# Tail of the kernel: last FFN down-projection product, final RMS norm and output stores

A Trainium2 kernel in raw Bass, reviewed for correctness before it was run.

## The reference

~~~python
import math
import jax, jax.numpy as jnp
from jax import lax
import numpy as np
D_MODEL = 2048
BATCH = 1
SEQ = 256
DEPTH = 1
N_MEM = 256
D_MIX = D_MODEL
RET_WIDTH = D_MIX // 2
LRU_WIDTH = D_MIX - RET_WIDTH
RET_HEADS = 4
RET_HEAD_DIM = RET_WIDTH // RET_HEADS
RET_CHUNK = 128
ROPE_BASE = 10000.0
LRU_BLOCKS = 8
LRU_BLOCK_DIM = LRU_WIDTH // LRU_BLOCKS
LRU_CONV = 4
LRU_C = 8.0
XA_HEADS = 4
XA_HEAD_DIM = D_MODEL // XA_HEADS
D_FF = 5632
FFN_CONV = 3
EPS = 1e-6
IN_COLS = 4 * RET_WIDTH + 2 * LRU_WIDTH
kernel_name = 'hymba_retention_rglru_block'
def rms_norm(x, g):
    xf = x.astype(jnp.float32)
    y = xf * lax.rsqrt(jnp.mean(xf * xf, axis=-1, keepdims=True) + EPS)
    return (y * g.astype(jnp.float32)).astype(x.dtype)
def causal_dwconv(x, w, b):
    K, C = w.shape
    y = lax.conv_general_dilated(x, w[:, None, :].astype(x.dtype), window_strides=(1,),
                                 padding=((K - 1, 0),), dimension_numbers=('NWC', 'WIO', 'NWC'),
                                 feature_group_count=C)
    return y + b.astype(x.dtype)
def rotary(t, pos):
    half = t.shape[-1] // 2
    inv = ROPE_BASE ** (-jnp.arange(half, dtype=jnp.float32) / half)
    ang = pos.astype(jnp.float32)[..., None] * inv
    cos = jnp.cos(ang)[:, :, None, :]
    sin = jnp.sin(ang)[:, :, None, :]
    t1, t2 = t[..., :half], t[..., half:]
    return jnp.concatenate([t1 * cos - t2 * sin, t1 * sin + t2 * cos], axis=-1)
def retention(q, k, v):
    B, S, H, Dk = q.shape
    Dv = v.shape[-1]
    C = RET_CHUNK
    N = S // C
    log_g = jnp.log(1.0 - 2.0 ** (-5.0 - jnp.arange(H, dtype=jnp.float32)))
    idx = jnp.arange(C, dtype=jnp.float32)
    diff = idx[:, None] - idx[None, :]
    intra = jnp.where(diff >= 0, jnp.exp(log_g[:, None, None] * jnp.maximum(diff, 0.0)), 0.0)
    q_dec = jnp.exp(log_g[:, None] * (idx + 1.0))[None, :, :, None]
    k_dec = jnp.exp(log_g[:, None] * (C - 1.0 - idx))[None, :, :, None]
    chunk_dec = jnp.exp(log_g * C)[None, :, None, None]
    def to_chunks(t):
        return t.reshape(B, N, C, H, t.shape[-1]).transpose(1, 0, 3, 2, 4)
    def step(state, qkv):
        qc, kc, vc = qkv
        s = jnp.einsum('bhid,bhjd->bhij', qc, kc) * intra
        inner = jnp.einsum('bhij,bhje->bhie', s, vc)
        cross = jnp.einsum('bhid,bhde->bhie', qc * q_dec, state)
        state = state * chunk_dec + jnp.einsum('bhjd,bhje->bhde', kc * k_dec, vc)
        return state, inner + cross
    state0 = jnp.zeros((B, H, Dk, Dv), jnp.float32)
    _, out = lax.scan(step, state0, (to_chunks(q), to_chunks(k), to_chunks(v)))
    return out.transpose(1, 0, 3, 2, 4).reshape(B, S, H, Dv)
def rg_lru(u, w_a, b_a, w_x, b_x, lam):
    B, S, W = u.shape
    uf = u.astype(jnp.float32)
    ub = uf.reshape(B, S, LRU_BLOCKS, LRU_BLOCK_DIM)
    r = jax.nn.sigmoid(jnp.einsum('bsnc,ncd->bsnd', ub, w_a.astype(jnp.float32)) + b_a.astype(jnp.float32)).reshape(B, S, W)
    i = jax.nn.sigmoid(jnp.einsum('bsnc,ncd->bsnd', ub, w_x.astype(jnp.float32)) + b_x.astype(jnp.float32)).reshape(B, S, W)
    log_a = LRU_C * r * jax.nn.log_sigmoid(lam.astype(jnp.float32))
    a = jnp.exp(log_a)
    b = jnp.sqrt(-jnp.expm1(2.0 * log_a)) * (i * uf)
    def combine(lhs, rhs):
        a1, b1 = lhs
        a2, b2 = rhs
        return a1 * a2, a2 * b1 + b2
    _, h = lax.associative_scan(combine, (a, b), axis=1)
    return h.astype(u.dtype)
def hybrid_mixer(xn, pos, w_in, ret_g, conv_w, conv_b, w_a, b_a, w_x, b_x, lam, w_out):
    B, S, _ = xn.shape
    h = xn @ w_in
    R, L = RET_WIDTH, LRU_WIDTH
    q, k, v, g, u, y = jnp.split(h, [R, 2 * R, 3 * R, 4 * R, 4 * R + L], axis=-1)
    shp = (B, S, RET_HEADS, RET_HEAD_DIM)
    rq = rotary(q.reshape(shp).astype(jnp.float32), pos)
    rk = rotary(k.reshape(shp).astype(jnp.float32), pos) * (RET_HEAD_DIM ** -0.5)
    rv = v.reshape(shp).astype(jnp.float32)
    ret = retention(rq, rk, rv)
    ret = ret * lax.rsqrt(jnp.mean(ret * ret, axis=-1, keepdims=True) + EPS)
    ret = (ret.reshape(B, S, R) * ret_g.astype(jnp.float32) * jax.nn.silu(g.astype(jnp.float32))).astype(xn.dtype)
    uc = causal_dwconv(u, conv_w, conv_b)
    lru = rg_lru(uc, w_a, b_a, w_x, b_x, lam) * jax.nn.gelu(y)
    return jnp.concatenate([ret, lru], axis=-1) @ w_out
def cross_attend(xn, memn, wq, wk, wv, wo):
    B, S, _ = xn.shape
    M = memn.shape[1]
    q = (xn @ wq).reshape(B, S, XA_HEADS, XA_HEAD_DIM)
    k = (memn @ wk).reshape(B, M, XA_HEADS, XA_HEAD_DIM)
    v = (memn @ wv).reshape(B, M, XA_HEADS, XA_HEAD_DIM)
    scores = jnp.einsum('bshd,bmhd->bhsm', q, k).astype(jnp.float32) * (XA_HEAD_DIM ** -0.5)
    p = jax.nn.softmax(scores, axis=-1).astype(v.dtype)
    o = jnp.einsum('bhsm,bmhd->bshd', p, v).reshape(B, S, XA_HEADS * XA_HEAD_DIM)
    return o @ wo
def conv_ffn(xn, w_up, conv_w, conv_b, w_down):
    h = causal_dwconv(xn @ w_up, conv_w, conv_b)
    a, b = jnp.split(h, 2, axis=-1)
    return (jax.nn.silu(a) * b) @ w_down
def setup_inputs(seed: int = 0) -> dict:
    key = jax.random.key(seed)
    ks = jax.random.split(key, 28)
    f32 = jnp.float32
    def nrm(k, shape, fan_in):
        return jax.random.normal(k, shape, f32) * (fan_in ** -0.5)
    def gain(k, shape):
        return 1.0 + 0.02 * jax.random.normal(k, shape, f32)
    def bias(k, shape):
        return 0.01 * jax.random.normal(k, shape, f32)
    x = jax.random.normal(ks[0], (BATCH, SEQ, D_MODEL), f32)
    mem = jax.random.normal(ks[1], (BATCH, N_MEM, D_MODEL), f32)
    offset = jax.random.randint(ks[2], (BATCH, 1), 0, 4096, dtype=jnp.int32)
    positions = (offset + jnp.arange(SEQ, dtype=jnp.int32)[None, :]).astype(jnp.int32)
    u = jax.random.uniform(ks[12], (DEPTH, LRU_WIDTH), f32, minval=0.9, maxval=0.999)
    a0 = u ** (1.0 / LRU_C)
    rg_lambda = jnp.log(a0) - jnp.log1p(-a0)
    return {
        'x': x,
        'mem': mem,
        'positions': positions,
        'norm1_g': gain(ks[3], (DEPTH, D_MODEL)),
        'w_in': nrm(ks[4], (DEPTH, D_MODEL, IN_COLS), D_MODEL),
        'ret_g': gain(ks[5], (DEPTH, RET_WIDTH)),
        'rg_conv_w': nrm(ks[6], (DEPTH, LRU_CONV, LRU_WIDTH), LRU_CONV),
        'rg_conv_b': bias(ks[7], (DEPTH, LRU_WIDTH)),
        'rg_wa': nrm(ks[8], (DEPTH, LRU_BLOCKS, LRU_BLOCK_DIM, LRU_BLOCK_DIM), LRU_BLOCK_DIM),
        'rg_ba': bias(ks[9], (DEPTH, LRU_BLOCKS, LRU_BLOCK_DIM)),
        'rg_wx': nrm(ks[10], (DEPTH, LRU_BLOCKS, LRU_BLOCK_DIM, LRU_BLOCK_DIM), LRU_BLOCK_DIM),
        'rg_bx': bias(ks[11], (DEPTH, LRU_BLOCKS, LRU_BLOCK_DIM)),
        'rg_lambda': rg_lambda,
        'w_out': nrm(ks[13], (DEPTH, D_MIX, D_MODEL), D_MIX),
        'norm2_g': gain(ks[14], (DEPTH, D_MODEL)),
        'norm_mem_g': gain(ks[15], (DEPTH, D_MODEL)),
        'xa_wq': nrm(ks[16], (DEPTH, D_MODEL, D_MODEL), D_MODEL),
        'xa_wk': nrm(ks[17], (DEPTH, D_MODEL, D_MODEL), D_MODEL),
        'xa_wv': nrm(ks[18], (DEPTH, D_MODEL, D_MODEL), D_MODEL),
        'xa_wo': nrm(ks[19], (DEPTH, D_MODEL, D_MODEL), D_MODEL),
        'norm3_g': gain(ks[20], (DEPTH, D_MODEL)),
        'ffn_w_up': nrm(ks[21], (DEPTH, D_MODEL, 2 * D_FF), D_MODEL),
        'ffn_conv_w': nrm(ks[22], (DEPTH, FFN_CONV, 2 * D_FF), FFN_CONV),
        'ffn_conv_b': bias(ks[23], (DEPTH, 2 * D_FF)),
        'ffn_w_down': nrm(ks[24], (DEPTH, D_FF, D_MODEL), D_FF),
        'final_g': gain(ks[25], (D_MODEL,)),
    }
def reference(x, mem, positions, norm1_g, w_in, ret_g, rg_conv_w, rg_conv_b, rg_wa, rg_ba,
              rg_wx, rg_bx, rg_lambda, w_out, norm2_g, norm_mem_g, xa_wq, xa_wk, xa_wv, xa_wo,
              norm3_g, ffn_w_up, ffn_conv_w, ffn_conv_b, ffn_w_down, final_g):
    for l in range(DEPTH):
        x = x + hybrid_mixer(rms_norm(x, norm1_g[l]), positions, w_in[l], ret_g[l],
                             rg_conv_w[l], rg_conv_b[l], rg_wa[l], rg_ba[l], rg_wx[l], rg_bx[l],
                             rg_lambda[l], w_out[l])
        memn = rms_norm(mem, norm_mem_g[l])
        x = x + cross_attend(rms_norm(x, norm2_g[l]), memn, xa_wq[l], xa_wk[l], xa_wv[l], xa_wo[l])
        x = x + conv_ffn(rms_norm(x, norm3_g[l]), ffn_w_up[l], ffn_conv_w[l], ffn_conv_b[l], ffn_w_down[l])
    return rms_norm(x, final_g)
_drawn_inputs = setup_inputs
def setup_inputs(seed=0):
    import zlib
    import numpy as np
    out = dict(_drawn_inputs(seed))
    spreads = {}
    factors = {'norm1_g': 3.171,
     'ret_g': 6.429,
     'rg_conv_b': 3.195,
     'rg_ba': 8.0,
     'rg_bx': 8.0,
     'norm2_g': 8.0,
     'norm_mem_g': 8.0,
     'norm3_g': 12.353,
     'ffn_conv_b': 24.126,
     'final_g': 7.406}
    for name, (base, spread) in spreads.items():
        noise = np.random.default_rng([zlib.crc32(name.encode()), seed]).standard_normal(out[name].shape)
        drawn = base * np.exp(spread * noise) if base else spread * noise
        out[name] = __import__('jax').numpy.asarray(drawn.astype(out[name].dtype))
    for name, factor in factors.items():
        out[name] = (out[name] * factor).astype(out[name].dtype)
    return out
~~~

## The kernel before

This version passed the check below.

Parts that the change does not touch are left out, as marked.

~~~python
from contextlib import ExitStack
import numpy as np
import concourse.bass as bass
from concourse import mybir
F32 = mybir.dt.float32
F32R = mybir.dt.float32r
I32 = mybir.dt.int32
ALU = mybir.AluOpType
ACT = mybir.ActivationFunctionType
AX_X = mybir.AxisListType.X
ds = bass.ds
P = 128
D = 2048
T = 256
TT = T // P
KT = D // P
R = 1024
RH = 4
RD = R // RH
LB = 8
XH = 4
XD = D // XH
FF = 5632
EPS = 1e-6
NF = FF // P
GF = 4
NG = NF // GF
CG = 512
NCG = D // CG
C_VM, C_KM = 0, 16
C_YU = C_KM + KT
C_V = C_YU + 16
C_H = C_V + 8
C_OP = C_H + 6 * RH
C_Q = C_OP + 16
C_XO = C_Q + KT
C_F = C_XO + 16
NC = C_F + 2 * NF + NF
W_YU, W_H, W_Q = 0, 16, 40
PAN = 1024
WIDE_ORDER = ((0, 0), (0, 1), (0, 2), (1, 0), (1, 1), (1, 2), (0, 3), (1, 3))
VM_ORDER = ((0, 0), (1, 0), (0, 1), (1, 1), (0, 2), (1, 2), (0, 3), (1, 3))
WARM = 9
MEM_PIECES = ((0, 1), (1, 2), (2, 4), (4, 8), (8, 12), (12, 16))
O_GM, O_G1, O_G2, O_G3 = 0, KT, 2 * KT, 3 * KT
O_RETG = 4 * KT
O_CW = O_RETG + R // P
O_CB = O_CW + 4 * LB
O_BA, O_BX, O_LAM = O_CB + LB, O_CB + 2 * LB, O_CB + 3 * LB
O_INV = O_LAM + LB
O_FC = O_INV + 1
NCOL = O_FC + 4 * 2 * NF
# ... lines 53 to 73 left out
def build(nc, stream, cols, xin, memin, xt_in, memt_in, first_in, pos, gates, decay, ident_in, gfin_in, out):
    with ExitStack() as ctx:
        def sb(name, shape, dt=F32):
            return ctx.enter_context(nc.sbuf_tensor(name, shape, dt))
        def sem(name):
            return ctx.enter_context(nc.semaphore(name))
# ... lines 80 to 83 left out
        with ExitStack() as lent:
            lent.enter_context(nc.sbuf_tensor("mix_low", [P, 12, 2, T], F32))
            q_rows = lent.enter_context(nc.sbuf_tensor("q_rows", [P, TT, XD], F32))
            q_blocks = lent.enter_context(nc.sbuf_tensor("q_blocks", [P, 4, 4, TT, 32], F32))
# ... lines 88 to 104 left out
        with ExitStack() as early:
            gel, dmask, scrg, scr, vbuf = (early.enter_context(nc.sbuf_tensor(n, shape, F32)) for n, shape in (
# ... lines 107 to 124 left out
        Q_BANKS = (4, 0, 4, 2)
# ... lines 126 to 129 left out
        ps = ctx.enter_context(nc.psum_tensor("ps", [P, 8, 512], F32))
# ... lines 131 to 173 left out
        def q_move(i, q):
            return (tmp[q * 32:(q + 1) * 32, 0:4, :].rearrange("p j (t i b) -> p j t i b", t=TT, i=4)[:, :, :, i, :],
                    q_blocks[i * 32:(i + 1) * 32, q])
        def mem_tile(f):
            return kT[:, f, :] if f else first_mem[:, KT:]
        def two(bank):
            return bank.rearrange("p (a b) -> p a b", a=2)
        block = ctx.enter_context(nc.Block())
        @block.sync
        def _(sp):
            def load_mem(r):
                k0, k1 = MEM_PIECES[r]
                sp.dma_start(kT[:, k0:k1, :], memt_in[:, k0:k1, :]).then_inc(mem_in[r], 16)
            def load_panel(s):
                sp.dma_start(raw[:, s, :], stream[s]).then_inc(raw_landed[s], 16)
            def load_halves(s, between=None):
                sp.dma_start(raw[:, s, :CG], stream[s, :, :CG]).then_inc(half_landed[s], 16)
                if between:
                    between()
                sp.dma_start(raw[:, s, CG:], stream[s, :, CG:]).then_inc(raw_landed[s], 16)
            load_halves(0, lambda: load_mem(1))
            load_mem(2)
            load_halves(1)
            load_panel(2)
            load_panel(3)
            load_mem(3)
            with sp.Fori(1, NC // 2) as m:
                for s in range(4):
                    sp.wait_ge(lo_done, 4 * m + (s - 3))
                    sp.dma_start(raw[:, s, :], stream[4 * m + s]).then_inc(raw_landed[s], 16)
            for tt in range(TT):
                for i, n in enumerate((0, 3, 2, 1)):
                    sp.wait_ge(out_ready[i % 2], 2 * tt + (i // 2 + 1))
                    sp.dma_start(out[tt * P:(tt + 1) * P, n * CG:(n + 1) * CG],
                                 zout[:, tt, n * CG:(n + 1) * CG]).then_inc(out_sem, 16)
            sp.wait_ge(out_sem, 16 * 4 * TT)
        @block.gpsimd
        def _(pool):
            nc.gpsimd.memset(ones[:], 1.0).then_inc(ones_set, 1)
            pool.wait_ge(raw_landed[1], 16)
            pool.dma_start(ident[:], ident_in).then_inc(ident_in_s, 16)
            pool.dma_start(scr[:, 2, :].bitcast(I32), pos).then_inc(pos_in, 16)
            pool.wait_ge(lru_lo, LB)
            pool.dma_start(xres[:], xin.rearrange("(t p) d -> p t d", p=P)).then_inc(xres_in, 16)
            pool.wait_ge(sc_done, XH)
            pool.dma_start(gfin, gfin_in).then_inc(gfin_sem, 16)
        @block.tensor
        def _(pe):
            def mm(o, l, r, start, stop):
                return nc.tensor.matmul(o, l, r, start=start, stop=stop, skip_group_check=True)
            def narrow(m, pr, lhs, at={}, pairs=0):
                acc = ps[:, 4 + pr, :]
                for s in range(2):
                    pe.wait_ge(lo_done, 4 * m + (2 * pr + s + 1))
                    kk = 8 * s
                    while kk < 8 * s + 8:
                        if kk in at:
                            pairs = at[kk]() or pairs
                        ks = range(kk, kk + 2 if pairs else kk + 1)
                        pairs = max(pairs - 1, 0)
                        for k in ks:
                            mm(acc, whi[:, 2 * pr + s, (k - 8 * s) * P:(k - 8 * s + 1) * P],
                               lhs[:, k].rearrange("p a b -> p (a b)"), k == 0, False)
                        for k in ks:
                            last = mm(acc[:, :T], wlo[:, 2 * pr + s, (k - 8 * s) * P:(k - 8 * s + 1) * P],
                                      lhs[:, k, 0, :], False, k == KT - 1)
                        kk += len(ks)
                    last.then_inc(panels_used, 1)
            def wide(m, pr, lhs, kts, banks, start, stop, mid=None, before=None):
                for s in range(2):
                    if not before:
                        pe.wait_ge(lo_done, 4 * m + (2 * pr + s + 1))
                    for k in range(2):
# ... lines 247 to 252 left out
                        for tt in range(TT):
# ... lines 254 to 258 left out
                            last = mm(o, x_lo, hi, False, end)
                    last.then_inc(panels_used, 1)
                    if s == 0 and mid:
                        mid()
            def row_of():
                pe.wait_ge(diag_ready, 1)
                for tt in range(TT):
                    last = mm(bankA[:, tt * P:(tt + 1) * P], ones[:], tmp[:, 6, tt * P:(tt + 1) * P], True, True)
                last.then_inc(row_done, 1)
            def norm_tr(g):
                pe.wait_ge(stage_ready, 2 * g + 2)
                for j in range(4):
# ... lines 271 to 276 left out
                    if j % 2:
                        last.then_inc(nt_tr, 1)
            def first_use(n, kt, s, k):
                pe.wait_ge(mt_lo, kt + 1)
                if k == 0:
                    pe.wait_ge(lo_done, 2 * n + s + 1)
            def opening(g):
                for kt in range(4):
# ... lines 285 to 298 left out
                    if kt % 2:
                        last.then_inc(panels_used, 1)
            pe.wait_ge(ones_set, 1)
            for i in range(WARM):
# ... lines 303 to 315 left out
            def gates_of(n1):
                pe.wait_ge(uc_ready, n1)
                pe.wait_ge(gw_in, 16 * n1)
                mm(bankA[:, :T], gw[:, :P], scr[:, 3, :], True, True)
                mm(bankA[:, T:], gw[:, P:], scr[:, 3, :], True, True).then_inc(gates_done, 1)
            pe.wait_ge(xt_lo, KT - 2)
            narrow(C_YU // 2, 0, xT, {KT - 2: lambda: wait_for(xt_lo, KT)})
# ... lines 323 to 329 left out
            def ret_scores(h):
# ... lines 331 to 333 left out
                for e in range(2):
                    last = mm(bankA[:, T:T + P], scr[:, 2 + e, P:], scr[:, e, P:], e == 0, e == 1)
                last.then_inc(s_done, 1)
            def ret_out(h):
                pe.wait_ge(sm_ready, 2 * h + 2)
# ... lines 339 to 341 left out
                mm(bankB[:, RD:], s0[:, P:2 * P], v0, True, False)
                mm(bankB[:, RD:], s0[:, 2 * P:3 * P], v1, False, True).then_inc(r_done, 1)
            def ret_tr(h1):
                pe.wait_ge(rn_ready, 2 * h1)
                for e in range(2):
                    for it in range(TT):
                        last = nc.tensor.transpose(bankA[:, e * T + it * P:e * T + (it + 1) * P],
                                                   scr[:, 6 + it, e * P:(e + 1) * P], ident[:])
                last.then_inc(t_done, 1)
            def head(h, tail):
                m = C_H // 2 + 3 * h
# ... lines 353 to 377 left out
            def scores(h1):
                pe.wait_ge(k_ready, h1)
                pe.wait_ge(qT_ready, h1)
                for tt in range(TT):
                    o, t = bankA[:, tt * T:(tt + 1) * T], slice(tt * P, (tt + 1) * P)
                    for f in range(4):
                        mm(o, q_hi[:, f, t], k_head[:, 0, f, :], f == 0, False)
                        mm(o, q_hi[:, f, t], k_head[:, 1, f, :], False, False)
                        last = mm(o, q_lo[:, f, t], k_head[:, 0, f, :], False, f == 3)
                last.then_inc(sc_done, 1)
            def probs_tr(h1):
                pe.wait_ge(pn_ready, 2 * h1)
                for mt in range(2):
                    for tt in range(TT):
                        last = nc.tensor.transpose(bankB[:, mt * T + tt * P:mt * T + (tt + 1) * P],
                                                   scr[:, tt, mt * P:(mt + 1) * P], ident[:])
                last.then_inc(pt_done, 1)
            def attend(h1):
                pe.wait_ge(pT_ready, h1)
                pe.wait_ge(v_ready, h1)
                for j in range(4):
                    o = (bankA, bankB)[j // 2][:, j % 2 * T:(j % 2 + 1) * T]
                    for mt in range(2):
# ... lines 401 to 403 left out
                        last = mm(o, v_lo, p_head[:, 0, mt, :], False, mt == 1)
                last.then_inc(pv_done, 1)
            for h in range(XH):
                for n in range(4):
# ... lines 408 to 416 left out
            for half in range(2):
                for n, (g, kp) in enumerate(WIDE_ORDER):
# ... lines 419 to 422 left out
                        mid = lambda: attend(XH - 1)
                    elif half == 0 and 2 <= n < 5:
                        mid = lambda: (scores, probs_tr, attend)[n - 2](XH)
                    elif n == 7 and half:
                        mid = lambda: norm_tr(6)
                    wide(C_XO // 2 + 4 * half + n // 2, n % 2, mixT, range(4 * kp, 4 * kp + 4), 2 * g, kp == 0, kp == 3, mid)
            def up_wide(m, half, first=False):
                for kp in range(4):
                    n = 4 * half + kp
                    if first:
                        pe.wait_ge(nt_lo, KT + 4 * kp + 4)
                    wide(m + n // 2, n % 2, xT, range(4 * kp, 4 * kp + 4), 4 + 2 * half, kp == 0, kp == 3,
                         (lambda: norm_tr(7)) if first and kp == 0 else None)
            def down(m, g, k0=0, groups=NCG):
                pe.wait_ge(down_ready, g)
                for n in range(groups):
                    wide(m + n // 2, n % 2, mixT, range(k0, k0 + GF), 2 * (n % 2), True, True)
            up_wide(C_F // 2, 0, True)
            up_wide(C_F // 2, 1)
            with pe.Fori(1, NG - 2) as g:
                m = C_F // 2 - 2 + 6 * g
                up_wide(m, 0)
                up_wide(m, 1)
                down(m + 4, g)
            for m in (NC // 2 - 14, NC // 2 - 10):
                up_wide(m, 0)
                up_wide(m, 1)
            down(NC // 2 - 6, NG - 2)
            down(NC // 2 - 4, NG - 1, GF)
            down(NC // 2 - 2, NG, 2 * GF, 2)
            for tt in range(TT):
                for n in range(2):
                    for k in range(GF):
                        if tt == 0 and k % 2 == 0:
                            pe.wait_ge(lo_done, 2 * NC - 4 + 2 * n + k // 2 + 1)
                        w = slice(k % 2 * CG, (k % 2 + 1) * CG)
                        hi, lo = whi[:, 2 * n + k // 2, w], wlo[:, 2 * n + k // 2, w]
                        x_hi, x_lo = (mixT[:, 2 * GF + k, j, tt * P:(tt + 1) * P] for j in range(2))
                        mm(ps[:, 2 * n + tt, :], x_hi, hi, k == 0, False)
                        mm(ps[:, 2 * n + tt, :], x_hi, lo, False, False)
                        last = mm(ps[:, 2 * n + tt, :], x_lo, hi, False, k == GF - 1)
                    last.then_inc(fin_prod, 1)
        @block.scalar
        def _(act):
            ch = Chain(act, chain_a)
            A = nc.scalar.activation
            def split(m, pr, s):
                act.wait_ge(raw_landed[2 * pr + s], 16 * m + 32)
                act.wait_ge(panels_used, 4 * m + (2 * pr + s + 1))
                A(whi[:, 2 * pr + s, :], raw[:, 2 * pr + s, :], ACT.Copy).then_inc(hi_done, 1)
            def step(m, pr, do0=None, do1=None, do2=None):
                act.wait_ge(panels_used, 4 * m + (2 * pr + 2))
                if do0:
                    do0()
                split(m, pr, 0)
                if do1:
                    do1()
                split(m, pr, 1)
                if do2:
                    do2()
            def copy_hl(pr):
                A(hl[:, pr, :], ps[:, 4 + pr, T:], ACT.Copy).then_inc(hl_copied, 1)
            def sqrt_ms(n):
                act.wait_ge(ms_ready, n + 1)
                A(sm_[:, 1, :], sm_[:, 0, :], ACT.Sqrt).then_inc(rt_ready, 1)
            def hi_tiles(src, dst, gain, f0, s):
                for j in range(2):
                    A(dst[:, f0 + j, 0, :], src[:, j, :], ACT.Copy,
                      scale=par[:, ds(f0 + (gain + j), 1)]).then_inc(s, 1)
            act.dma_start(first_mem, first_in).then_inc(mem_in[0], 16)
            act.dma_start(par[:, :O_FC], cols[:, :O_FC]).then_inc(par_in, 16)
            act.wait_ge(ones_set, 1)
            ch.link(A(lg[:, 1, :], ones[:, :LB], ACT.Copy))
            def mem_hi(r):
                act.wait_ge(mem_in[r], 16)
                for f in range(*MEM_PIECES[r]):
                    A(mixT[:, f, 0, :], mem_tile(f), ACT.Copy, scale=first_mem[:, f:f + 1]).then_inc(mt_hi, 1)
            def first_half(s, half):
                act.wait_ge((half_landed, raw_landed)[half][s], 16)
                w = slice(half * CG, (half + 1) * CG)
                A(whi[:, s, w], raw[:, s, w], ACT.Copy).then_inc((half_hi, hi_done)[half], 1)
            def first(s):
                act.wait_ge(raw_landed[s], 16)
                A(whi[:, s, :], raw[:, s, :], ACT.Copy).then_inc(hi_done, 1)
            mem_hi(0)
            first_half(0, 0)
# ... lines 509 to 520 left out
            def squares_done(n):
                A(sm_[:, 2, :], ssum[:, :, 0], ACT.Copy).then_inc(ss_done, 1)
                sqrt_ms(n)
            def load_rows(rows, src, tt, landed):
# ... lines 525 to 531 left out
            def lam_exp():
                act.wait_ge(lam_e0, 1)
                A(lg[:, 1, :], lg[:, 0, :], ACT.Exp, scale=-1.0).then_inc(lam_e1, 1)
            def sines():
                act.wait_ge(trig_r, 1)
                A(tmp[:, 4, :], tmp[:, 3, :], ACT.Sin).then_inc(trig_s, 1)
                A(tmp[:, 5, :], tmp[:, 3, :], ACT.Sin, scale=0.5).then_inc(trig_s, 1)
            side = {0: lambda: load_mem(4), 1: lambda: load_mem(5), 2: lambda: mem_hi(4), 3: lam_exp,
                    4: lambda: mem_hi(5), (8, 2): load_taps, 12: sines}
# ... lines 541 to 548 left out
            def load_x(i):
                if i:
                    act.wait_ge(xt_lo, 2 * i)
                act.dma_start(xstage, xt_in[:, 2 * i:2 * i + 2, :]).then_inc(x_in, 16)
            def x_hi(i):
                act.wait_ge(x_in, 16 * i + 16)
                hi_tiles(xstage, xT, O_G1, 2 * i, xt_hi)
            def keep_keys(g):
                for tt in range(TT):
                    A(km_rows[:, tt, :], ps[:, (4, 2, 4, 0)[g] + tt, :], ACT.Copy, scale=rcol[:, 0, tt:tt + 1]).then_inc(km_kept, 1)
            def move_keys(g, i):
                act.wait_ge(km_turned, 2 * g + 2)
# ... lines 561 to 581 left out
            with act.Fori(0, LB) as n:
# ... lines 583 to 586 left out
                def u1():
                    act.wait_ge(un_ready, n + 1)
                    A(scr[:, 3, :], scr[:, 2, :], ACT.Identity, scale=par[:, ds(4 * n + (O_CW + 3), 1)],
                      bias=par[:, ds(n + O_CB, 1)]).then_inc(uc0_done, 1)
                def y1():
                    act.wait_ge(gates_done, n + 1)
                    ch.link(A(scr[:, 4, :], bankA[:, :T], ACT.Tanh, scale=0.5, bias=halves[:, ds(n, 1)]))
                    A(scr[:, 5, :], bankA[:, T:], ACT.Tanh, scale=0.5, bias=halves[:, ds(n + LB, 1)]).then_inc(i_ready, 1)
                    ch.mark(A(lru_t[:, n, :], scr[:, 4, :], ACT.Tanh, scale=cs[:, ds(n, 1)], bias=cs[:, ds(n, 1)]))
                def y2():
# ... lines 597 to 602 left out
            def lru_root(n):
                if not isinstance(n, int) or n > 0:
                    act.wait_ge(lru_h, n)
                A(tmp[:, 4, :], lru_t[:, n, :], ACT.Sqrt, scale=-1.0).then_inc(lru_s, 1)
            def lru_part(n):
                act.wait_ge(lru_h, n + 1)
                A(mixT[:, LB + n, 0, :], tmp[:, 5, :], ACT.Copy).then_inc(lru_hi, 1)
            ch.wait()
            for n in range(8):
# ... lines 612 to 616 left out
            def silus(h1):
                act.wait_ge(g_ready, 2 * h1)
                for e in range(2):
                    A(scrg[:, 2 + e, :], scrg[:, e, :], ACT.Tanh, scale=0.5).then_inc(sg_done, 1)
            def ret_parts(h1):
                act.wait_ge(ret_o, 2 * h1)
                for e in range(2):
                    A(mixT[:, 2 * (h1 - 1) + e, 0, :], scr[:, 6 + e, :], ACT.Copy).then_inc(ret_hi, 1)
            def ret_squares(h):
                act.wait_ge(r_done, h + 1)
                for it in range(TT):
                    if it:
                        act.wait_ge(ssr_done, 2 * h + 1)
                    A(tmp[:, 6, :], bankB[:, it * RD:(it + 1) * RD], ACT.Square,
                      accum_out=sm_[:, 4, it:it + 1]).then_inc(ssr_done, 1)
            def ret_root(h):
                act.wait_ge(msr_ready, h + 1)
                A(sm_[:, 6, :], sm_[:, 5, :], ACT.Sqrt).then_inc(rtr_ready, 1)
            def head(h, tail):
                m, n = C_H // 2 + 3 * h, LB // 2 + h
# ... lines 637 to 645 left out
            def stage_squares(g):
                act.wait_ge(stage_ready, 2 * g + 2)
                for tt in range(TT):
                    if g + tt:
                        act.wait_ge(stage_squared, 2 * g + tt)
                    A(junk[:], stage(g, tt), ACT.Square, accum_out=ssum[:, tt, g % 4:g % 4 + 1]).then_inc(stage_squared, 1)
            def norm_hi(g, gain):
                for b in range(2):
# ... lines 654 to 681 left out
            def exps(h):
                act.wait_ge(nb_ready, h + 1)
                for tt in range(TT):
                    A(scr[:, tt, :], bankA[:, tt * T:(tt + 1) * T], ACT.Exp, scale=sm_[:, 4, tt:tt + 1],
                      bias=sm_[:, 6, tt:tt + 1], accum_out=sm_[:, 7, tt:tt + 1]).then_inc(p_ready, 1)
            def take_values(h1):
                A(v_heads[:, 0], vm[:, :, ds(XD * h1 - XD, XD)], ACT.Copy).then_inc(v_hi_done, 1)
# ... lines 689 to 693 left out
            def keep_query(h):
                for tt in range(TT):
                    A(q_rows[:, tt, :], ps[:, Q_BANKS[h] + tt, :], ACT.Copy).then_inc(q_kept, 1)
            def move_query(h, i):
                act.wait_ge(q_turned, 2 * h + 2)
# ... lines 699 to 704 left out
            def out_parts(h1):
                act.wait_ge(pv_done, h1)
                for b in range(2):
                    A(mixT[:, ds(4 * h1 + (2 * b - 4), 2), 0, :], two((bankA, bankB)[b]), ACT.Copy).then_inc(ot_hi, 1)
            def scaled_exps(h):
                exps(h - 1)
# ... lines 711 to 725 left out
            def keep_rows(half):
                for tt in range(TT):
                    A(rows_of[:, tt, :], ps[:, 4 + 2 * half + tt, :], ACT.Copy,
                      scale=rcol[:, 3, tt:tt + 1]).then_inc(rows_kept, 1)
            def move_blocks(g, half, i):
                act.wait_ge(blocks_turned, 4 * g + (2 * half + 2))
# ... lines 732 to 734 left out
            def set_taps(g, half, k0):
                act.wait_ge(blocks_moved, 32 * g + (16 * half + 16))
                for k in (k0, k0 + 1):
                    c = 4 * (8 * g + (2 * k + half)) + O_FC
                    A(conv[half][:, k, :], turned[half][:, k, :], ACT.Identity, scale=par[:, ds(c + 2, 1)],
                      bias=par[:, ds(c + 3, 1)]).then_inc(tap_set, 1)
            def silu4(g):
                act.wait_ge(gate_taps, 4 * g + 4)
                A(conv[0], conv[0], ACT.Silu).then_inc(gate_silu, 1)
            def hidden_hi(g, k0=0):
                act.wait_ge(hid4_ready, g + 1)
                A(mixT[:, k0:k0 + GF, 0, :], conv[1], ACT.Copy).then_inc(hid4_hi, 1)
            def ffn_pass(m, g, tail=None, downs=True, k0=0):
                def at(n, do0=None, do1=None, do2=None):
# ... lines 749 to 755 left out
                    at(0, None, None, (lambda: hidden_hi(g - 1)) if short else None)
                    at(1)
                    at(2)
                at(3, lambda: keep_rows(0))
                at(4, None, lambda: move_blocks(g, 0, 0), lambda: move_blocks(g, 0, 1))
                at(5, (lambda: hidden_hi(g - 1, k0)) if full else None,
                   lambda: move_blocks(g, 0, 2), lambda: move_blocks(g, 0, 3))
                at(6, lambda: set_taps(g, 0, 0), lambda: set_taps(g, 0, 2))
                at(7, lambda: keep_rows(1))
                if downs:
                    at(8, None, lambda: move_blocks(g, 1, 0), lambda: move_blocks(g, 1, 1))
                    at(9, None, lambda: move_blocks(g, 1, 2), lambda: move_blocks(g, 1, 3))
                    at(10, lambda: set_taps(g, 1, 0), lambda: set_taps(g, 1, 2), lambda: silu4(g))
                    at(11)
            act.wait_ge(fpar_in, 16)
            act.wait_ge(tok_scale, 1)
            ffn_pass(C_F // 2, 0, None, False)
            ffn_pass(C_F // 2 + 4, 1, "full")
            with act.Fori(2, NG - 2) as g:
                ffn_pass(C_F // 2 - 2 + 6 * g, g, "short")
            ffn_pass(NC // 2 - 14, NG - 2, "short", False)
            ffn_pass(NC // 2 - 10, NG - 1, "full", True, GF)
            for n in range(NCG):
                step(NC // 2 - 4 + n // 2, n % 2, None, None, None if n else lambda: hidden_hi(NG - 1, 2 * GF))
            def squares(n, tt, done):
                act.wait_ge(fin_added, 2 * NCG * (NG - 1) + done + 1)
                if done:
                    act.wait_ge(ss_done, 2 + done)
                A(junk[:], xres[:, tt, n * CG:(n + 1) * CG], ACT.Square,
                  accum_out=ssum[:, tt, n:n + 1]).then_inc(ss_done, 1)
            for n in range(2):
                step(NC // 2 - 2, n, None, None, lambda: [squares(n, tt, 2 * n + tt) for tt in range(TT)])
            ch.link(A(sm_[:, 7, :], sm_[:, 4, :], ACT.Sqrt))
            for tt in range(TT):
                for n in (2, 3):
                    squares(n, tt, 2 + 2 * tt + n)
                act.wait_ge(ms_ready, 5 + tt)
                A(sm_[:, 1, tt:tt + 1], sm_[:, 0, tt:tt + 1], ACT.Sqrt).then_inc(rt_ready, 1)
                act.wait_ge(fin_rms, tt + 1)
                for n in (3, 1):
                    z = zout[:, tt, n * CG:(n + 1) * CG]
                    A(z, z, ACT.Copy, scale=rcol[:, 4, tt:tt + 1]).then_inc(out_ready[1], 1)
        @block.vector
        def _(dve):
            V = nc.vector
            ch = Chain(dve, chain_v)
            def split(m, pr, s):
                dve.wait_ge(hi_done, 4 * m + (2 * pr + s + 5))
                V.tensor_tensor(wlo[:, 2 * pr + s, :], raw[:, 2 * pr + s, :], f32(whi[:, 2 * pr + s, :]),
                                ALU.subtract).then_inc(lo_done, 1)
            def step(m, pr, do0=None, do1=None, do2=None):
                dve.wait_ge(panels_used, 4 * m + (2 * pr + 2))
                if do0:
                    do0()
                split(m, pr, 0)
                if do1:
                    do1()
                split(m, pr, 1)
                if do2:
                    do2()
            def narrow_sum(w, pr, dst):
                dve.wait_ge(hl_copied, w + 1)
                return V.tensor_tensor(dst, ps[:, 4 + pr, :T], hl[:, pr, :], ALU.add)
            def lo_tiles(src, dst, gain, f0, s):
                for j in range(2):
                    V.scalar_tensor_tensor(out=dst[:, f0 + j, 1, :], in0=src[:, j, :],
                                           scalar=par[:, ds(f0 + (gain + j), 1)], in1=f32(dst[:, f0 + j, 0, :]),
                                           op0=ALU.mult, op1=ALU.subtract).then_inc(s, 1)
            def mean_of(src):
                V.tensor_scalar(sm_[:, 0, :], src, 1.0 / D, EPS, ALU.mult, ALU.add).then_inc(ms_ready, 1)
            def inv_root(n):
                dve.wait_ge(rt_ready, n + 1)
                ch.link(V.reciprocal(rcol[:, n, :], sm_[:, 1, :]))
            def diag_of(n):
                for tt in range(TT):
                    last = V.tensor_scalar(tmp[:, 6, tt * P:(tt + 1) * P], ident[:], rcol[:, n, tt:tt + 1], None, ALU.mult)
                last.then_inc(diag_ready, 1)
            def read_row():
                dve.wait_ge(row_done, 1)
                V.tensor_copy(row[:], bankA[:, :T]).then_inc(row_read, 1)
                dve.wait_ge(row_read, 1)
            def mem_lo(r):
                for f in range(*MEM_PIECES[r]):
                    dve.wait_ge(mt_hi, f + 1)
                    V.scalar_tensor_tensor(out=mixT[:, f, 1, :], in0=mem_tile(f), scalar=first_mem[:, f:f + 1],
                                           in1=f32(mixT[:, f, 0, :]), op0=ALU.mult, op1=ALU.subtract).then_inc(mt_lo, 1)
            def first_half(s, half):
                dve.wait_ge((half_hi, hi_done)[half], s + 1)
# ... lines 844 to 846 left out
            def first(s):
                dve.wait_ge(hi_done, s + 1)
                V.tensor_tensor(wlo[:, s, :], raw[:, s, :], f32(whi[:, s, :]), ALU.subtract).then_inc(lo_done, 1)
            mem_lo(0)
            first_half(0, 0)
# ... lines 852 to 860 left out
            def rms(n):
                dve.wait_ge(ss_done, n + 1)
                mean_of(sm_[:, 2, :])
                inv_root(n)
# ... lines 865 to 867 left out
            def abs_lambda():
                lam = par[:, O_LAM:O_LAM + LB]
                ch.link(V.tensor_scalar(lg[:, 2, :], lam, -1.0, None, ALU.mult))
                V.tensor_tensor(lg[:, 0, :], lam, lg[:, 2, :], ALU.max).then_inc(lam_e0, 1)
            def log_sigmoid():
                lam = par[:, O_LAM:O_LAM + LB]
# ... lines 874 to 884 left out
            def log_sigmoid_end():
# ... lines 886 to 891 left out
                V.tensor_scalar(halves[:, 2 * LB:], par[:, O_RETG:O_RETG + LB], 0.5, None, ALU.mult)
                V.tensor_tensor(cs[:], lg[:, 3, :], lg[:, 2, :], ALU.subtract).then_inc(halves_set, 1)
                dve.wait_ge(halves_set, 1)
            def angles():
# ... lines 896 to 911 left out
            TWO_PI = two_pi_parts()
            ROUND = 1.5 * 2.0 ** 23
            PI_IN = float(np.nextafter(np.float32(np.pi), np.float32(0)))
# ... lines 915 to 921 left out
            for n in range(16):
                g = {6: 0, 7: 1, 14: 2, 15: 3}.get(n)
                step(n // 2, n % 2, None if g is None else lambda: vm_out(g), side.get(n), side.get((n, 2)))
            def x_lo(i):
                dve.wait_ge(xt_hi, 2 * i + 2)
                lo_tiles(xstage, xT, O_G1, 2 * i, xt_lo)
# ... lines 928 to 1091 left out
            def softmax_max(h):
                dve.wait_ge(sc_done, h + 1)
                ch.link(V.tensor_reduce(sm_[:, 2, :], two(bankA), AX_X, ALU.max))
                V.tensor_tensor(sm_[:, 6, :], sm_[:, 2, :], sm_[:, 5, :], ALU.mult).then_inc(nb_ready, 1)
            def softmax_norm(h):
                dve.wait_ge(p_ready, 2 * h + 2)
                ch.link(V.reciprocal(sm_[:, 3, :], sm_[:, 7, :]))
                for tt in range(TT):
                    V.tensor_scalar(scr[:, tt, :], scr[:, tt, :], sm_[:, 3, tt:tt + 1], None, ALU.mult).then_inc(pn_ready, 1)
            def values_lo(h1):
                dve.wait_ge(v_hi_done, h1)
# ... lines 1103 to 1144 left out
            mean_of(sm_[:, 3, :])
            dve.wait_ge(rt_ready, 4)
            V.reciprocal(rcol[:, 3, :], sm_[:, 1, :]).then_inc(tok_scale, 1)
            def turn(g, half):
                dve.wait_ge(rows_kept, 4 * g + (2 * half + 2))
# ... lines 1150 to 1187 left out
                at(7, None, lambda: turn(g, 1), lambda: taps4(g, 0, 2))
                if downs:
                    at(8, lambda: add_down(0), lambda: taps4(g, 0, 3))
                    at(9, lambda: add_down(1))
                    at(10, lambda: add_down(2), lambda: taps4(g, 1, 0), lambda: taps4(g, 1, 1))
                    at(11, lambda: add_down(3), lambda: taps4(g, 1, 2), lambda: taps4(g, 1, 3))
            def add_down(n):
                for tt in range(TT):
                    x = xres[:, tt, n * CG:(n + 1) * CG]
                    V.tensor_tensor(x, ps[:, 2 * (n % 2) + tt, :], x, ALU.add).then_inc(fin_added, 1)
            ffn_pass(C_F // 2, 0, None, False)
            ffn_pass(C_F // 2 + 4, 1, "full")
            ch.enter(0, 12, 2)
            with dve.Fori(2, NG - 2) as g:
                ch.reg = g
                ffn_pass(C_F // 2 - 2 + 6 * g, g, "short")
            ch.leave(NG - 2)
            ffn_pass(NC // 2 - 14, NG - 2, "short", False)
            ffn_pass(NC // 2 - 10, NG - 1, "full", True, GF)
            for n in range(NCG):
                step(NC // 2 - 4 + n // 2, n % 2, lambda: add_down(n),
                     (lambda: hidden(NG - 1), lambda: hidden_lo(NG - 1, 2 * GF), None, None)[n])
            dve.wait_ge(gfin_sem, 16)
            def times_gain(cg, tiles, done):
                dve.wait_ge(fin_added, 2 * NCG * (NG - 1) + done)
                for tt in tiles:
                    ins = V.tensor_tensor(zout[:, tt, cg], xres[:, tt, cg], gfin[:, cg], ALU.mult)
                ch.mark(ins)
            for n in range(2):
                step(NC // 2 - 2, n, lambda: add_down(n))
            times_gain(slice(0, R), range(TT), 4)
            for tt in range(TT):
                for n in (2, 3):
                    dve.wait_ge(fin_prod, 2 * tt + n - 1)
                    x = xres[:, tt, n * CG:(n + 1) * CG]
                    V.tensor_tensor(x, ps[:, 2 * (n % 2) + tt, :], x, ALU.add).then_inc(fin_added, 1)
                times_gain(slice(3 * CG, D), (tt,), 6 + 2 * tt)
                dve.wait_ge(ss_done, 8 + 2 * tt)
                ch.link(V.tensor_reduce(sm_[:, 3, tt:tt + 1], ssum[:, tt, 0:4], AX_X, ALU.add))
                V.tensor_scalar(sm_[:, 0, tt:tt + 1], sm_[:, 3, tt:tt + 1], 1.0 / D, EPS,
                                ALU.mult, ALU.add).then_inc(ms_ready, 1)
                dve.wait_ge(rt_ready, 5 + tt)
                V.reciprocal(rcol[:, 4, tt:tt + 1], sm_[:, 1, tt:tt + 1]).then_inc(fin_rms, 1)
                dve.wait_ge(fin_rms, tt + 1)
                third = slice(2 * CG, 3 * CG)
                V.tensor_scalar(zout[:, tt, :CG], zout[:, tt, :CG], rcol[:, 4, tt:tt + 1], None,
                                ALU.mult).then_inc(out_ready[0], 1)
                V.scalar_tensor_tensor(out=zout[:, tt, third], in0=xres[:, tt, third], scalar=rcol[:, 4, tt:tt + 1],
                                       in1=gfin[:, third], op0=ALU.mult, op1=ALU.mult).then_inc(out_ready[0], 1)
def two_pi_parts():
    rest, parts = 2 * np.pi, []
    for _ in range(3):
        e = 2.0 ** (np.floor(np.log2(rest)) - 7)
        p = np.floor(rest / e) * e
        parts.append(float(p))
        rest -= p
    return parts + [float(np.float32(rest))]
def first_tile(gain, memt):
    return np.ascontiguousarray(np.concatenate([gain.reshape(KT, P).T, memt[:, 0, :]], 1))
def decays():
    j, i = np.arange(P)[:, None], np.arange(T)[None, :]
    out = np.zeros((P, RH, T))
    for h in range(RH):
        g = np.log1p(-(2.0 ** (-5.0 - h)))
        out[:, h] = np.where(i >= j, np.exp(g * np.maximum(i - j, 0)), 0.0) * RD ** -0.5
    return out.astype(np.float32)
def narrow_chunks(w):
    k, n = w.shape
    return w.reshape(k // P, P, n // P, P).transpose(2, 1, 0, 3).reshape(n // P, P, k)
def wide_chunks(w):
    k, n = w.shape
# ... lines 1259 to 1290 left out
def kernel(**inputs):
# ... lines 1292 to 1309 left out
    args = {n: nc.dram_tensor("in_" + n, v.shape, mybir.dt.from_np(v.dtype), kind="ExternalInput").ap()
            for n, v in arrays.items()}
    out = nc.dram_tensor("out_x", (T, D), F32, kind="ExternalOutput").ap()
# ... lines 1313 to 1316 left out
~~~

## The change

The change shortens the serial tail after the last matmuls. The last product, second token tile and last column group, is cut into two 256-column halves, so that adding and squaring the first half can overlap the matmuls of the second. The mean and epsilon move into the scale and bias of the Sqrt activation, which drops one vector instruction and its chain wait. ACT issues two of the last four output stores itself, so SP has fewer waits and stores to issue in sequence.

~~~diff
--- before.py
+++ after.py
@@ -200,13 +200,17 @@
             with sp.Fori(1, NC // 2) as m:
                 for s in range(4):
                     sp.wait_ge(lo_done, 4 * m + (s - 3))
                     sp.dma_start(raw[:, s, :], stream[4 * m + s]).then_inc(raw_landed[s], 16)
-            for tt in range(TT):
-                for i, n in enumerate((0, 3, 2, 1)):
-                    sp.wait_ge(out_ready[i % 2], 2 * tt + (i // 2 + 1))
-                    sp.dma_start(out[tt * P:(tt + 1) * P, n * CG:(n + 1) * CG],
-                                 zout[:, tt, n * CG:(n + 1) * CG]).then_inc(out_sem, 16)
+            def store(tt, n):
+                sp.dma_start(out[tt * P:(tt + 1) * P, n * CG:(n + 1) * CG],
+                             zout[:, tt, n * CG:(n + 1) * CG]).then_inc(out_sem, 16)
+            for i, n in enumerate((0, 3, 2, 1)):
+                sp.wait_ge(out_ready[i % 2], i // 2 + 1)
+                store(0, n)
+            for i, n in enumerate((0, 2)):
+                sp.wait_ge(out_ready[0], i + 3)
+                store(1, n)
             sp.wait_ge(out_sem, 16 * 4 * TT)
         @block.gpsimd
         def _(pool):
             nc.gpsimd.memset(ones[:], 1.0).then_inc(ones_set, 1)
@@ -449,20 +453,26 @@
                 up_wide(m, 1)
             down(NC // 2 - 6, NG - 2)
             down(NC // 2 - 4, NG - 1, GF)
             down(NC // 2 - 2, NG, 2 * GF, 2)
+            def part(tt, n, k, c, width):
+                w = slice(k % 2 * CG + c, k % 2 * CG + c + width)
+                hi, lo = whi[:, 2 * n + k // 2, w], wlo[:, 2 * n + k // 2, w]
+                x_hi, x_lo = (mixT[:, 2 * GF + k, j, tt * P:(tt + 1) * P] for j in range(2))
+                o = ps[:, 2 * n + tt, c:c + width]
+                mm(o, x_hi, hi, k == 0, False)
+                mm(o, x_hi, lo, False, False)
+                return mm(o, x_lo, hi, False, k == GF - 1)
             for tt in range(TT):
                 for n in range(2):
                     for k in range(GF):
                         if tt == 0 and k % 2 == 0:
                             pe.wait_ge(lo_done, 2 * NC - 4 + 2 * n + k // 2 + 1)
-                        w = slice(k % 2 * CG, (k % 2 + 1) * CG)
-                        hi, lo = whi[:, 2 * n + k // 2, w], wlo[:, 2 * n + k // 2, w]
-                        x_hi, x_lo = (mixT[:, 2 * GF + k, j, tt * P:(tt + 1) * P] for j in range(2))
-                        mm(ps[:, 2 * n + tt, :], x_hi, hi, k == 0, False)
-                        mm(ps[:, 2 * n + tt, :], x_hi, lo, False, False)
-                        last = mm(ps[:, 2 * n + tt, :], x_lo, hi, False, k == GF - 1)
+                        last = part(tt, n, k, 0, CG // (1 + tt * n))
                     last.then_inc(fin_prod, 1)
+            for k in range(GF):
+                last = part(1, 1, k, T, T)
+            last.then_inc(fin_prod, 1)
         @block.scalar
         def _(act):
             ch = Chain(act, chain_a)
             A = nc.scalar.activation
@@ -782,20 +792,33 @@
                 if done:
                     act.wait_ge(ss_done, 2 + done)
                 A(junk[:], xres[:, tt, n * CG:(n + 1) * CG], ACT.Square,
                   accum_out=ssum[:, tt, n:n + 1]).then_inc(ss_done, 1)
+            def half_squares(half):
+                act.wait_ge(fin_added, 2 * NCG * (NG - 1) + 8 + half)
+                act.wait_ge(ss_done, 9 + half)
+                A(junk[:, :T], xres[:, 1, 3 * CG + half * T:3 * CG + (half + 1) * T], ACT.Square,
+                  accum_out=ssum[:, 1, 3 + half:4 + half]).then_inc(ss_done, 1)
             for n in range(2):
                 step(NC // 2 - 2, n, None, None, lambda: [squares(n, tt, 2 * n + tt) for tt in range(TT)])
             ch.link(A(sm_[:, 7, :], sm_[:, 4, :], ACT.Sqrt))
             for tt in range(TT):
-                for n in (2, 3):
-                    squares(n, tt, 2 + 2 * tt + n)
+                squares(2, tt, 4 + 2 * tt)
+                if tt:
+                    for half in range(2):
+                        half_squares(half)
+                else:
+                    squares(3, tt, 5)
                 act.wait_ge(ms_ready, 5 + tt)
-                A(sm_[:, 1, tt:tt + 1], sm_[:, 0, tt:tt + 1], ACT.Sqrt).then_inc(rt_ready, 1)
+                A(sm_[:, 1, tt:tt + 1], sm_[:, 3, tt:tt + 1], ACT.Sqrt, scale=1.0 / D,
+                  bias=lg[:, 5, 0:1]).then_inc(rt_ready, 1)
                 act.wait_ge(fin_rms, tt + 1)
                 for n in (3, 1):
                     z = zout[:, tt, n * CG:(n + 1) * CG]
                     A(z, z, ACT.Copy, scale=rcol[:, 4, tt:tt + 1]).then_inc(out_ready[1], 1)
+                    if tt:
+                        act.wait_ge(out_ready[1], 4 if n == 1 else 3)
+                        act.dma_start(out[P:, n * CG:(n + 1) * CG], z).then_inc(out_sem, 16)
         @block.vector
         def _(dve):
             V = nc.vector
             ch = Chain(dve, chain_v)
@@ -1214,19 +1237,22 @@
                     ins = V.tensor_tensor(zout[:, tt, cg], xres[:, tt, cg], gfin[:, cg], ALU.mult)
                 ch.mark(ins)
             for n in range(2):
                 step(NC // 2 - 2, n, lambda: add_down(n))
+            V.tensor_scalar(lg[:, 5, 0:1], lg[:, 5, 0:1], 0.0, EPS, ALU.mult, ALU.add)
             times_gain(slice(0, R), range(TT), 4)
             for tt in range(TT):
-                for n in (2, 3):
-                    dve.wait_ge(fin_prod, 2 * tt + n - 1)
-                    x = xres[:, tt, n * CG:(n + 1) * CG]
-                    V.tensor_tensor(x, ps[:, 2 * (n % 2) + tt, :], x, ALU.add).then_inc(fin_added, 1)
-                times_gain(slice(3 * CG, D), (tt,), 6 + 2 * tt)
-                dve.wait_ge(ss_done, 8 + 2 * tt)
-                ch.link(V.tensor_reduce(sm_[:, 3, tt:tt + 1], ssum[:, tt, 0:4], AX_X, ALU.add))
-                V.tensor_scalar(sm_[:, 0, tt:tt + 1], sm_[:, 3, tt:tt + 1], 1.0 / D, EPS,
-                                ALU.mult, ALU.add).then_inc(ms_ready, 1)
+                widths = (CG, CG) if tt == 0 else (CG, T, T)
+                c = 2 * CG
+                for i, width in enumerate(widths):
+                    dve.wait_ge(fin_prod, 2 * tt + i + 1)
+                    x = xres[:, tt, c:c + width]
+                    b = c - 2 * CG
+                    V.tensor_tensor(x, ps[:, 2 * (b // CG) + tt, b % CG:b % CG + width], x, ALU.add).then_inc(fin_added, 1)
+                    c += width
+                times_gain(slice(3 * CG, D), (tt,), 6 + 3 * tt)
+                dve.wait_ge(ss_done, 8 + 3 * tt)
+                V.tensor_reduce(sm_[:, 3, tt:tt + 1], ssum[:, tt, 0:4 + tt], AX_X, ALU.add).then_inc(ms_ready, 1)
                 dve.wait_ge(rt_ready, 5 + tt)
                 V.reciprocal(rcol[:, 4, tt:tt + 1], sm_[:, 1, tt:tt + 1]).then_inc(fin_rms, 1)
                 dve.wait_ge(fin_rms, tt + 1)
                 third = slice(2 * CG, 3 * CG)
~~~

## The check

The check is the build for the chip, then a run in the instruction-level simulator with its race detector on. The run must end, and the outputs must be finite and agree with the reference within bounds. The ways it can end:

A. it passes
B. a data race: two accesses to the same memory (SBUF, PSUM or DRAM) that nothing orders, a PSUM bank conflict among them
C. a semaphore race: a wait that different increments can meet, or an increment or clear that is not ordered with a wait and can change what the wait sees
D. deadlock or hang: instructions wait on each other for ever, whether the build finds the cycle, the simulator stops, or the run times out
E. NaN or inf turns up in an output or on the way
F. wrong values: finite, but they differ from the reference by more than the check allows
G. a read of memory that was never written or still holds another tile's data, or an access out of bounds
H. the build refuses the kernel: no space, an operand or instruction that the hardware rules do not allow, or a check of the builder such as low-precision accumulation
I. the chip stops the program with an error

## The review, before the run

**PSUM, bank 3 (least trust).** `part` writes `o = ps[:, 2 * n + tt, c:c + width]`. `ps` is `[P, 8, 512]` F32, so the middle index is one 2 KiB bank.
- For `tt=1, n=1` the loop writes `ps[:, 3, 0:256]` and raises `fin_prod` to 4. With no wait, PE then runs `part(1, 1, k, T, T)` for four k: twelve matmuls into `ps[:, 3, 256:512]`, ending at `fin_prod` 5.
- DVE at `tt=1, i=1` waits `2 * tt + i + 1` = 4. It has `b = 512`, so it reads `ps[:, 3, 0:256]`.
- Nothing orders that read against PE's second half; overlapping them is the purpose of the split. The columns are disjoint, but the bank and all four quadrants are the same.
- The Trainium skill's PSUM page says two engines on one bank and quadrant collide even at disjoint columns, and that guarding must be by bank.
- The old tail never did this: PE filled banks 0, 2, 1, 3 in turn, and DVE read only a finished bank. The visible earlier code also keeps to whole banks: `gates_of`, `ret_tr` and `attend` each raise one increment after all their pieces, and `narrow_sum` waits for `hl_copied` before DVE reads the bank ACT read.
- A detector that works on banks must flag this. One that compares only bytes would not.

**Written bits.** The second half's `start` at k=0 clears the bits of all of bank 3. The first half is complete, its data stays, and nothing accumulates onto it again. `gates_of` already puts two starts in one bank. Safe.

**Banks 0 to 3 reused after `add_down`.** PE's first `part` for each n waits on `lo_done`, which DVE raises after the matching `add_down`. Safe.

**`fin_prod`.** Increments 1, 2, 3, 4, 5; waits 1, 2 then 3, 4, 5. Matches.

**`fin_added`, above the base.** Four from `add_down`, then 5, 6 for tt=0 and 7, 8, 9 for tt=1. `squares` waits 5, 6, 7; `half_squares` waits 8, 9; `times_gain` waits 6 and 9. Matches.

**`ss_done`.** Two earlier plus four gives 6. tt=0 reaches 8; tt=1 reaches 9, 10, 11. `half_squares` waits 9 and 10, which also protects `junk`. DVE waits `8 + 3 * tt` = 8 and 11. Matches.

**`ms_ready`, `rt_ready`, `fin_rms`.** Still one increment per tile, against 5+tt, 5+tt and tt+1.

**Removed `ch.link` on the reduce.** It also covered the `zout` writes marked by `times_gain`. They remain ordered: the later `tensor_reduce` raises `ms_ready`, ACT waits for it and raises `rt_ready`, and DVE waits for that before scaling `zout` in place. ACT's reads follow `fin_rms`.

**Bias `lg[:, 5, 0:1]`.** It is written well before the reduce on the same engine, so `ms_ready` covers ACT's read. It needs slot 5 to exist and hold a finite value, since 0 times NaN stays NaN. The definition and log-sigmoid lines are not shown; small risk.

**`ssum[:, 1, 4:5]`.** It needs a last dimension of at least 5. The old explicit `0:4` slice suggests spare room; the shape is not shown.

**Stores.** SP issues six and ACT two, each adding 16 to `out_sem`: 128, equal to `16 * 4 * TT`. SP waits `out_ready[0]` at 1, 2, 3, 4 and `out_ready[1]` at 1, 2. ACT waits for its own third and fourth increments before its DMAs. Every block of `out` is stored once: no semaphore race and no hang.

**Indices and numerics.** `w` stays inside the 1024-column panel, and `b // CG`, `b % CG` give bank 3, columns 0 and 256. `Sqrt(sum / D + EPS)` is the same formula.

Chances: A 14%, B 76%, C 1%, D 1%, E 2%, F 1%, G 3%, H 1%, I 1%.

Forecast: B.

## The result

The version failed with a data race.

~~~text
PsumBankConflict: PSUM bank conflict (core 0): DVE READ(ps) and the earlier PE WRITE(ps) both use PSUM bank 3, partitions 0-31, and nothing orders them: the earlier instruction is PE instruction #6883 and engine DVE is only synchronized with PE instructions through #6871. Two engines may not access one 2048-byte PSUM bank within the same 32-partition quadrant at the same time, reads included and whether or not their bytes overlap (here partitions 0-127 on PE and 0-127 on DVE): the bank is one single-ported RAM per partition and the hardware does not arbitrate. On trn2 the NEFF runs to completion and NRT reports TRAINIUM_NC_ERROR_TYPE_PSUM_COLLISION (NRT_EXEC_COMPLETED_WITH_ERR, code 1004), a colliding read can return corrupted data and a colliding Activation or DVE write is mostly dropped; measured for every pairing of a PE write, an Activation read or write and a DVE read or write in one block, clean across quadrants and across banks. Order the two with a semaphore wait, or put them on different banks. (neuron-cc's scheduler fences such pairs, in a pass concourse does not run; Tile serializes the accesses to each PSUM bank.)
Prior Instruction I-4772 :  PE Matmult out=[dt.float32@ps_set+1792:[[4096, 128], [1, 256]]] in=[dt.float32r@whi_set+3840:[[4096, 128], [1, 256]], dt.float32r@mixT_set+6016:[[8192, 128], [1, 128]]] start_tensor_calc=False stop_tensor_calc=True tile_size=(128, 128) tile_position=(0, 0)  update:S[fin_prod]++1
Current Instruction I-9453 : DVE TensorTensor wait:S[fin_prod]>=4 out=[dt.float32@xres_set+3584:[[4096, 128], [1, 256]]] in=[dt.float32@ps_set+1536:[[4096, 128], [1, 256]], dt.float32@xres_set+3584:[[4096, 128], [1, 256]]] op=AluOpType.add  update:S[fin_added]++1
~~~

## The repair

A later version passed the same check. Against the failing version:

~~~diff
--- before.py
+++ after.py
@@ -452,19 +452,19 @@
                 up_wide(m, 0)
                 up_wide(m, 1)
             down(NC // 2 - 6, NG - 2)
             down(NC // 2 - 4, NG - 1, GF)
             down(NC // 2 - 2, NG, 2 * GF, 2)
             def part(tt, n, k, c, width):
                 w = slice(k % 2 * CG + c, k % 2 * CG + c + width)
                 hi, lo = whi[:, 2 * n + k // 2, w], wlo[:, 2 * n + k // 2, w]
                 x_hi, x_lo = (mixT[:, 2 * GF + k, j, tt * P:(tt + 1) * P] for j in range(2))
-                o = ps[:, 2 * n + tt, c:c + width]
+                o = ps[:, 4, :T] if c else ps[:, 2 * n + tt, :width]
                 mm(o, x_hi, hi, k == 0, False)
                 mm(o, x_hi, lo, False, False)
                 return mm(o, x_lo, hi, False, k == GF - 1)
             for tt in range(TT):
                 for n in range(2):
                     for k in range(GF):
                         if tt == 0 and k % 2 == 0:
                             pe.wait_ge(lo_done, 2 * NC - 4 + 2 * n + k // 2 + 1)
                         last = part(tt, n, k, 0, CG // (1 + tt * n))
@@ -1240,20 +1240,20 @@
                 step(NC // 2 - 2, n, lambda: add_down(n))
             V.tensor_scalar(lg[:, 5, 0:1], lg[:, 5, 0:1], 0.0, EPS, ALU.mult, ALU.add)
             times_gain(slice(0, R), range(TT), 4)
             for tt in range(TT):
                 widths = (CG, CG) if tt == 0 else (CG, T, T)
                 c = 2 * CG
                 for i, width in enumerate(widths):
                     dve.wait_ge(fin_prod, 2 * tt + i + 1)
                     x = xres[:, tt, c:c + width]
-                    b = c - 2 * CG
-                    V.tensor_tensor(x, ps[:, 2 * (b // CG) + tt, b % CG:b % CG + width], x, ALU.add).then_inc(fin_added, 1)
+                    bank = 4 if i == 2 else 2 * i + tt
+                    V.tensor_tensor(x, ps[:, bank, :width], x, ALU.add).then_inc(fin_added, 1)
                     c += width
                 times_gain(slice(3 * CG, D), (tt,), 6 + 3 * tt)
                 dve.wait_ge(ss_done, 8 + 3 * tt)
                 V.tensor_reduce(sm_[:, 3, tt:tt + 1], ssum[:, tt, 0:4 + tt], AX_X, ALU.add).then_inc(ms_ready, 1)
                 dve.wait_ge(rt_ready, 5 + tt)
                 V.reciprocal(rcol[:, 4, tt:tt + 1], sm_[:, 1, tt:tt + 1]).then_inc(fin_rms, 1)
                 dve.wait_ge(fin_rms, tt + 1)
                 third = slice(2 * CG, 3 * CG)
                 V.tensor_scalar(zout[:, tt, :CG], zout[:, tt, :CG], rcol[:, 4, tt:tt + 1], None,
~~~

## Which parts matter

Each of these was run through the same check:

- only the part of the repair at lines 461 to 461 (from `o = ps[:, 2 * n + tt, c:c + width]`) of the failing version: gave wrong values ("output 0 (1, 256, 2048): relative error 1.037e-01 (under 2e-2 is asked for); farthest at (0, 178, 1891): 6.0289154052734375 for -11.223812103271484")
- only the part of the repair at lines 1249 to 1250 (from `b = c - 2 * CG`) of the failing version: failed with a data race, as before

## Why

**The fault.** The last product, second token tile and last column group, was cut into two column halves that both stayed in PSUM bank 3. In `part`, `o = ps[:, 2 * n + tt, c:c + width]` gives `ps[:, 3, 0:256]` for the first half and `ps[:, 3, 256:512]` for the second. PE raises `fin_prod` to 4 after the first half and goes on at once into `last = part(1, 1, k, T, T)`. Nothing on PE waits for the vector engine there.

**The message, decoded.**
- The vector instruction waits `S[fin_prod]>=4`. Its PSUM input is at offset 1536 = 3 × 512, which is bank 3, column 0, 256 wide. Its `xres` offset 3584 = 2048 + 1536, so tt = 1 and c = 3 × CG. That is the trip i = 1, where `dve.wait_ge(fin_prod, 2 * tt + i + 1)` asks for 4.
- The PE instruction writes offset 1792 = 3 × 512 + 256, which is bank 3, column 256. Its `whi` offset 3840 = 3 × 1024 + 768 is panel slot 3, column 768 = CG + T, so k = 3 with c = T. Its `mixT` offset 6016 = 11 × 512 + 256 + 128 is tile 11 = 2 × GF + 3, low part, second token tile. It stops the group and increments `fin_prod`. It is therefore the last matmul of the second half.
- PE is known to be done only through #6871, and the conflicting instruction is #6883. The difference of 12 is four k times three matmuls: the whole second half is unordered against the read.

The byte ranges are disjoint, but the rule is per bank and 32-partition quadrant, and both sides use all 128 partitions.

**The repair.** `o = ps[:, 4, :T] if c else ps[:, 2 * n + tt, :width]` moves the second half to bank 4. On the vector side, `bank = 4 if i == 2 else 2 * i + tt` and `ps[:, bank, :width]` read it there. While the vector engine reads bank 3, PE now writes bank 4. This cures the conflict rather than silencing it, and it keeps the overlap that the split was made for.

Bank 4 is free by then. It last held an up-projection, which ACT copies out in `keep_rows(0)`. ACT's later splits of panels follow that copy, and PE waits on the `lo_done` increments that depend on those splits before it reaches the tail.

**The runs of parts.** All the changed lines belong to the cure, and neither side is enough.
- With the PE line alone, the result is wrong values. The read at i = 2 still takes `ps[:, 3, 256:512]`, which no longer receives the second half. By the code it holds what the last two-group `down` left for column group 1, though no run prints those contents. The farthest error, row 178 and column 1891, lies in the second token tile and in columns 1792 to 2047, exactly the region of that read.
- With the vector lines alone, the race stays as before, because PE still writes the second half into bank 3.

**The rest of the change.** The moved stores, the Sqrt with scale and bias, the extra `ssum` column and the new semaphore counts are untouched in the version that passed.

**Not settled.** No run shows how much time the split gains. Raising the wait at i = 1 to 5 would also order the pair, at the cost of the overlap; not run.

## On a chip

Yes, most likely. The Trainium skill's PSUM page reports, as measured on trn2, that a TensorE write and a VectorE read of one bank and quadrant collide even at disjoint columns: the run ends with status 1004 and colliding reads mostly get wrong data. That the two really meet in time here rests on the code, since PE starts the second half with no wait just as the vector engine is released to read the first.

## The review in hindsight

The review was right on both letter and place. The deciding step was to turn `2 * n + tt` and the column slice into a bank number for both halves and then ask what orders the read against the matmuls after the increment: "Nothing orders that read against PE's second half; overlapping them is the purpose of the split." Its count of twelve unordered matmuls is the distance from #6871 to #6883.

It left open whether the detector compares banks or bytes, and the run settled that for banks. The two places it marked as resting on lines not shown, `lg[:, 5, 0:1]` and the last dimension of `ssum`, did no harm: the repaired version passes with both unchanged.

## What to carry to other kernels

When a matmul output is split so that another engine can read the first part while PE computes the second, put the parts in different PSUM banks, or on different 32-partition quadrants. Disjoint columns of one bank are not enough. For each early semaphore increment, list what the producer writes to PSUM after it and compare bank numbers, not byte ranges, with what the woken engine reads or writes in PSUM. Moving an output to another bank must be done on the producer and the reader together, and the new bank's last reader must be ordered before the new write.
